# A change to a kernel

A Trainium2 kernel in raw Bass for eight cores. Each change is traced through the code before it is run; then its result is given, and at the end why.

## The inputs

From the reference program:

~~~python
D_MODEL = 1024
BATCH = 16
SEQ = 2048
DEPTH = 2
A_HEADS = 8
A_NOPE = 64
A_ROPE = 32
A_V = 64
A_Q_LORA = 256
A_KV_LORA = 128
ROPE_THETA = 10000.0
Q_BLOCK = 128
B_HEADS = 8
B_HEAD_DIM = 64
B_GROUPS = ((128, 1), (512, 4), (2048, 16))
C_HEADS = 8
C_KV_HEADS = 2
C_HEAD_DIM = 64
C_RADIUS = 128
N_BUCKETS = 32
MAX_DISTANCE = 1024
D_FF_DENSE = 2816
N_EXPERTS = 8
TOP_K = 2
D_FF_EXPERT = 3584
N_BRANCH = 3
EPS = 1e-6
NEG_INF = -1e30
A_COLS = A_Q_LORA + A_KV_LORA + A_ROPE
B_COLS = 3 * B_HEADS * B_HEAD_DIM
C_COLS = (C_HEADS + 2 * C_KV_HEADS) * C_HEAD_DIM
G_COLS = N_BRANCH * D_MODEL
IN_COLS = A_COLS + B_COLS + C_COLS + G_COLS
kernel_name = 'hybrid_gated_mla_dilated_swa_moe_encoder'
def setup_inputs(seed: int = 0) -> dict:
    key = jax.random.key(seed)
    ks = iter(jax.random.split(key, 32))
    n_dense = (DEPTH + 1) // 2
    n_moe = DEPTH // 2
    L = DEPTH
    def nrm(shape, scale):
        return jax.random.normal(next(ks), shape, jnp.float32) * scale
    def gain(shape):
        return 1.0 + nrm(shape, 0.05)
    return {
        'x': nrm((BATCH, SEQ, D_MODEL), 1.0),
        'norm1_g': gain((L, D_MODEL)),
        'w_in': nrm((L, D_MODEL, IN_COLS), D_MODEL ** -0.5),
        'q_norm_g': gain((L, A_Q_LORA)),
        'w_uq': nrm((L, A_Q_LORA, A_HEADS * (A_NOPE + A_ROPE)), A_Q_LORA ** -0.5),
        'kv_norm_g': gain((L, A_KV_LORA)),
        'w_ukv': nrm((L, A_KV_LORA, A_HEADS * (A_NOPE + A_V)), A_KV_LORA ** -0.5),
        'sink_logit': nrm((L, C_HEADS), 0.5),
        'rel_bias': nrm((N_BUCKETS, B_HEADS + C_HEADS), 0.5),
        'w_branch_a': nrm((L, A_HEADS * A_V, D_MODEL), (A_HEADS * A_V) ** -0.5),
        'w_branch_b': nrm((L, B_HEADS * B_HEAD_DIM, D_MODEL), (B_HEADS * B_HEAD_DIM) ** -0.5),
        'w_branch_c': nrm((L, C_HEADS * C_HEAD_DIM, D_MODEL), (C_HEADS * C_HEAD_DIM) ** -0.5),
        'w_out': nrm((L, D_MODEL, D_MODEL), D_MODEL ** -0.5),
        'norm2_g': gain((L, D_MODEL)),
        'ffn_w_gate': nrm((n_dense, D_MODEL, D_FF_DENSE), D_MODEL ** -0.5),
        'ffn_w_up': nrm((n_dense, D_MODEL, D_FF_DENSE), D_MODEL ** -0.5),
        'ffn_w_down': nrm((n_dense, D_FF_DENSE, D_MODEL), D_FF_DENSE ** -0.5),
        'router_w': nrm((n_moe, D_MODEL, N_EXPERTS), D_MODEL ** -0.5),
        'exp_w_gate': nrm((n_moe, N_EXPERTS, D_MODEL, D_FF_EXPERT), D_MODEL ** -0.5),
        'exp_w_up': nrm((n_moe, N_EXPERTS, D_MODEL, D_FF_EXPERT), D_MODEL ** -0.5),
        'exp_w_down': nrm((n_moe, N_EXPERTS, D_FF_EXPERT, D_MODEL), D_FF_EXPERT ** -0.5),
        'final_g': gain((D_MODEL,)),
    }
~~~

## The kernel

This version passes the check below. Parts that the changes do not touch are left out, as marked.

~~~python
import math
from contextlib import ExitStack
import numpy as np
import concourse.bass as bass
import concourse.mybir as mybir
from concourse.bass_utils import run_bass_kernel_spmd
F32 = mybir.dt.float32
BF16 = mybir.dt.bfloat16
I32 = mybir.dt.int32
AF = mybir.ActivationFunctionType
ALU = mybir.AluOpType
AX = mybir.AxisListType
S = 2048
D = 1024
KC = 8
NT = 4
TW = 512
# ... lines 18 to 20 left out
C0 = 1952
# ... lines 22 to 26 left out
GW = 2048
# ... lines 28 to 33 left out
NG = DFE // 512
# ... lines 35 to 45 left out
def _interval(ap):
# ... lines 47 to 50 left out
    lo = hi = ap.offset % ap.ap[0][0]
# ... lines 52 to 61 left out
class Prog:
# ... lines 63 to 78 left out
    def _new_sem(self, name):
        s = self.stack.enter_context(self.nc.semaphore(name))
        self.sems.append(s)
# ... lines 82 to 84 left out
        for (sp, lo, hi) in ivs:
# ... lines 86 to 137 left out
    def retire(self, groups):
        self.gen += 1
        for k in [k for k in self.state if k[0] in groups]:
            st = self.state.pop(k)
            for t in list(st[1]) + ([st[0]] if st[0] is not None else []):
                for (sp, lo, hi) in t[4]:
                    d = self.dead.setdefault(sp, {})
                    o = d.get((lo, hi, t[0]))
                    if o is None or o[1] < t[1]:
                        d[(lo, hi, t[0])] = t
    def op(self, eng, fn, reads=(), writes=(), aps=()):
        ivs = frozenset(v for v in map(_interval, aps) if v is not None)
        waits = self._deps(eng, reads, writes, ivs)
# ... lines 151 to 156 left out
        self.ops[eng].append((fn, waits, self.eng_sem[eng], 1))
        self._update(tok, reads, writes)
    def dma(self, eng, fn, slot, reads=(), writes=(), aps=()):
        ivs = frozenset(v for v in map(_interval, aps) if v is not None)
        waits = self._deps(eng, reads, writes, ivs)
        slot.count += 16
        tok = (slot.sem, slot.count, eng, True, ivs)
        self.ops[eng].append((fn, waits, slot.sem, 16))
        self._update(tok, reads, writes)
    def wait_all(self, eng, keys):
        waits = self._deps(eng, keys, ())
        self.ops[eng].append((None, waits, None, 0))
    def load_flags(self, aps, key):
        for eng in ENGS:
            waits = self._deps(eng, [key], ())
            for b, ap in aps:
                self.ops[eng].append((ap, waits, "flag", b))
# ... lines 174 to 222 left out
def _const_tables():
# ... lines 224 to 235 left out
    mult = np.zeros((16, 4, 512), np.float32)
# ... lines 237 to 240 left out
    mult = mult.reshape(16, GW)
    ident = np.eye(128, dtype=np.float32)
    return rope, oh, mult, ident
def build(nseq=NSEQ, dbg=None, stop=99, do_tables=True, xp=0, flags=()):
    nc = bass.Bass("TRN2", target_bir_lowering=False)
    def din(name, shape, dt=F32):
        return nc.dram_tensor(name, list(shape), dt, kind="ExternalInput").ap()
# ... lines 248 to 275 left out
    ebf_d = [nc.dram_tensor("ebf%d" % i, [NE * NG * 128, 4096], BF16, kind="Internal").ap() for i in range(3)]
# ... lines 277 to 280 left out
    gtab_d = nc.dram_tensor("gtab", [16, GW], BF16, kind="Internal").ap()
    tabb_d = nc.dram_tensor("tabb", [128, 8 * 640], BF16, kind="Internal").ap()
    tabc_d = nc.dram_tensor("tabc", [128, 8 * 384], BF16, kind="Internal").ap()
# ... lines 284 to 287 left out
    with ExitStack() as st:
        P = Prog(nc, st)
        def sb(name, shape, dt):
            return st.enter_context(nc.sbuf_tensor(name, list(shape), dt))
        xT = sb("xT", [128, KC, S], F32)
        hT = sb("hT", [128, KC, S], BF16)
        arena = sb("arena", [128, 49152], BF16)
        wx = sb("wx", [128, 7168], BF16)
# ... lines 296 to 303 left out
        psall = st.enter_context(nc.psum_tensor("ps", [128, 4096], F32))
        ps = [psall[:, i * 512:(i + 1) * 512] for i in range(8)]
        def cv(off, n, dt=BF16):
            if dt == BF16:
                return arena[:, off:off + n]
            return arena[:, off:off + 2 * n].bitcast(F32)
        slots = {}
        def slot(name):
            if name not in slots:
                slots[name] = Slot(P, name)
            return slots[name]
        PSK = [("PS", i) for i in range(8)]
        def mm(out, lhsT, rhs, start, stop, reads, writes):
            P.op("pe", lambda e: e.matmul(out, lhsT=lhsT, rhs=rhs, start=start, stop=stop), reads, writes, (lhsT, rhs))
        def tr(out, in_, reads, writes):
            P.op("pe", lambda e: e.transpose(out, in_, ident[:]), reads, writes, (in_,))
        def act(out, in_, func, reads, writes, scale=None, bias=None, accum=None):
            kw = {}
            if accum is not None:
                kw["accum_out"] = accum
            if scale is not None:
                kw["scale"] = scale
            if bias is not None:
                kw["bias"] = bias
            P.op("act", lambda e: e.activation(out=out, in_=in_, func=func, **kw), reads, writes, (out, in_) + ((accum,) if accum is not None else ()))
        def cp(eng, out, in_, reads, writes):
            if eng == "act":
                P.op("act", lambda e: e.activation(out=out, in_=in_, func=AF.Copy), reads, writes, (out, in_))
            else:
                P.op(eng, lambda e: e.tensor_copy(out=out, in_=in_), reads, writes, (out, in_))
        def tt(out, in0, in1, op, reads, writes, eng="dve"):
            P.op(eng, lambda e: e.tensor_tensor(out=out, in0=in0, in1=in1, op=op), reads, writes, (out, in0, in1))
# ... lines 336 to 348 left out
        def memset(eng, ap, val, writes):
            P.op(eng, lambda e: e.memset(ap, val), (), writes, (ap,))
        def dma(eng, out, in_, sl, reads, writes):
            P.dma(eng, lambda e: e.dma_start(out=out, in_=in_), sl, reads, writes, (out, in_))
# ... lines 353 to 361 left out
        def precast(n):
            for _ in range(n):
                if precast_todo:
                    w, r = precast_todo.pop(0)
                    src = exp_src[w][r * 128:(r + 1) * 128, :].rearrange("p (a c) -> (p a) c", c=2048)
                    dst = ebf_d[w][r * 128:(r + 1) * 128, :].rearrange("p (a c) -> (p a) c", c=2048)
# ... lines 368 to 381 left out
        U = 24576
# ... lines 383 to 387 left out
        R = U + 15872
# ... lines 389 to 426 left out
        def tables_load(h):
            for g, (w, off, back, at) in enumerate(TBG):
                row = (h + 8 * (g == 3)) * GW + g * 512 + 256
                src = bass.AP(gtab_d.tensor, row - back, [[1, 128], [1, w]])
                dma("sp", wx[:, at:at + w], src, slot("tbw%d" % g), [("D", "gtab", j) for j in range(4)], [("T", "tbw", g)])
        def tables_head(h):
            tbb = wx[:, 4640:5280]
            tbc = wx[:, 5280:5664]
            for g, (w, off, back, at) in enumerate(TBG):
                view = wx[:, at:at + w][:, w - 1::-1]
                out = tbc if g == 3 else tbb[:, off:off + w]
                if g == 0:
                    view = view.rearrange("p (a r) -> p r a", r=4)
                    out = out.rearrange("p (r a) -> p r a", r=4)
                cp("pool", out, view, [("T", "tbw", g)], [("T", "tb", g)])
            dma("sp", tabb_d[:, h * 640:(h + 1) * 640], tbb, slot("tabb"), [("T", "tb", g) for g in range(3)], [("D", "tabb", h)])
            dma("sp", tabc_d[:, h * 384:(h + 1) * 384], tbc, slot("tabc"), [("T", "tb", 3)], [("D", "tabc", h)])
        def attention(Q, K, V, scale, h, qkeys, kkeys, vkey, ychunk0, fillers=()):
# ... lines 445 to 448 left out
            fillers = list(fillers)
            nfill = len(fillers)
            steps = [(qt, k2) for qt in range(NT) for k2 in range(8)]
            queue = []
            done = 0
            def pv_one():
                b, k2, qt = queue.pop(0)
                ob = 4 + qt % 2
                for k in range(2):
                    mm(ps[ob][:, :], V[:, 2 * k2 + k, :], Pt[b][:, k * 512:(k + 1) * 512], k2 + k == 0, k2 == 7 and k == 1,
                       [("A", "Pt", b), vkey], [PSK[ob]])
                if k2 == 7:
                    qsl = slice(qt * TW, (qt + 1) * TW)
                    recip(rd[nr, :], ps[ob][dr, :], [PSK[ob]], [("W", "rd")])
                    tt(yT[nr, chunk, qsl], ps[ob][nr, :], rd[nr, :], ALU.mult, [PSK[ob], ("W", "rd")],
                       [("Y", chunk, qt, parity)] + YX)
            for si, (qt, k2) in enumerate(steps):
                b = si % 3
                s0 = 2 * (si % 2)
                for k in range(2):
                    kb = 2 * k2 + k
# ... lines 470 to 472 left out
                if si % 8 == 4 and h < 7:
                    P.wait_all("pool", [("A", "Pt", b)])
                    precast(1)
                queue.append((b, k2, qt))
                if len(queue) > 2:
                    pv_one()
                if done < nfill and done * len(steps) < (si + 1) * nfill:
                    fillers[done]()
                    done += 1
            while queue:
                pv_one()
        def early_a(l, part=None):
            rope = arena[:, 8192:12288].bitcast(F32)
            Wq = cv(R, 2048).rearrange("p (k h c) -> p k h c", k=2, h=8)
            Wkv = cv(R + 2048, 1024)
            Wa = cv(R + 3072, 3072).rearrange("p (k c) -> p k c", k=8)
            Wkpe = cv(R + 6144, 1024).rearrange("p (k c) -> p k c", k=8)
            Wvb = arena[:, 0:4096].rearrange("p (k c) -> p k c", k=8)
            win = w_in_d[l].rearrange("(k p) c -> p k c", p=128)
            if part != 1:
                dma("pool", Wa, win[:, :, 0:384], slot("Wa"), [], [("B", "Wa")])
                dma("pool", Wkpe[:, :, 0:96], win[:, :, 320:416], slot("Wkpe"), [], [("B", "Wkpe", 0)])
                dma("pool", Wkpe[:, :, 96:112], win[:, :, 400:416], slot("Wkpe"), [], [("B", "Wkpe", 1)])
                dma("pool", Wkpe[:, :, 112:128], win[:, :, 384:400], slot("Wkpe"), [], [("B", "Wkpe", 2)])
            if part != 0:
                dma("sp", rope, c_rope_d, slot("rope"), [], [("Y", "rope")])
                dma("pool", Wvb, win[:, :, B0 + 1024:B0 + 1536], slot("Wvb"), [], [("Y", "Wvb")])
                wuq = w_uq_d[l].rearrange("(k p) (h c) -> p k h c", p=128, h=8)
                for kc in range(2):
                    dma("pool", Wq[:, kc, :, 0:96], wuq[:, kc, :, :], slot("Wq%d" % kc), [], [("B", "Wq", 3 * kc + 0)])
# ... lines 503 to 509 stand in the diff
            sqA = arena[:, 18432:19968].rearrange("p (c t) -> p c t", c=3)
            sdA = arena[:, 19968:22016].bitcast(F32).rearrange("p (c t) -> p c t", c=2)
            kt1 = arena[:, 22016:23040].bitcast(F32)
            kt2 = arena[:, 23040:24064].bitcast(F32)
            Wq = cv(R, 2048).rearrange("p (k h c) -> p k h c", k=2, h=8)
            Wkv = cv(R + 2048, 1024)
            Wa = cv(R + 3072, 3072).rearrange("p (k c) -> p k c", k=8)
            Wkpe = cv(R + 6144, 1024).rearrange("p (k c) -> p k c", k=8)
            Wvb = arena[:, 0:4096].rearrange("p (k c) -> p k c", k=8)
            vst = [arena[:, 4096 + i * 768:4864 + i * 768] for i in range(2)]
            memset("pool", Vb[0][:, :, 64:128], 1.0, [("A", "V", 0)])
            memset("pool", Vb[1][:, :, 0:64], 1.0, [("A", "V", 1)])
            for i in range(2):
                memset("pool", vst[i].rearrange("p (q c) -> p q c", q=4)[:, :, 64:128], 1.0, [("Y", "vst1", i)])
            for t in range(NT):
                tsl = slice(t * TW, (t + 1) * TW)
                hk = [("H", kc, t) for kc in range(KC)]
                for c in range(3):
                    for kc in range(KC):
                        mm(ps[c][:, :], Wa[:, kc, c * 128:(c + 1) * 128], hT[:, kc, tsl], kc == 0, kc == KC - 1,
                           [("B", "Wa"), hk[kc]], [PSK[c]])
                for kc in range(KC):
                    mm(ps[3][:, :], Wkpe[:, kc, :], hT[:, kc, tsl], kc == 0, kc == KC - 1, [("B", "Wkpe", 0), ("B", "Wkpe", 1), ("B", "Wkpe", 2), hk[kc]], [PSK[3]])
                for c in range(3):
                    act(sqA[:, c, :], ps[c][:, :], AF.Square, [PSK[c]], [("Y", "sqA", c)])
# ... lines 535 to 561 left out
            def proj_chunks(h):
                hb = h % 2
                voff = 64 if hb else 0
                chunks = []
                def mk_t(t):
                    def f():
                        tsl = slice(t * TW, (t + 1) * TW)
                        for kc in range(2):
                            mm(ps[6][:, :], Wq[:, kc, h, :], qnT[:, kc, tsl], kc == 0, kc == 1,
                               [("B", "Wq", x) for x in range(3 * kc, 3 * kc + 3)] + [("Y", "qnT", kc, t)], [PSK[6]])
                        tt(Qb[hb][:, tsl], ps[6][:, :], rope[:, tsl], ALU.mult, [PSK[6], ("Y", "rope")], [("A", "Q", hb, t)])
                        mm(ps[7][0:64, :], Wkv[:, h * 128:h * 128 + 64], kvnT[:, tsl], True, True,
                           [("B", "Wkv"), ("Y", "kvnT", t)], [PSK[7]])
                        cp(EVAC, Kb[hb][0:64, tsl], ps[7][0:64, :], [PSK[7]], [("A", "K", hb, t)])
                    return f
                def mk_v(half):
                    def f():
                        bank = 6 + half
                        pv = ps[bank][:, :].rearrange("p (b c) -> p b c", b=8)
                        for j in range(8):
                            tb = half * 8 + j
                            mm(pv[:, j, :], kvnT[:, tb * 128:(tb + 1) * 128], Wkv[:, h * 128 + 64:h * 128 + 128], True, True,
                               [("B", "Wkv"), ("Y", "kvnT", tb // 4)], [PSK[bank]])
                        cp(EVAC, Vb[hb][:, half * 8:half * 8 + 8, voff:voff + 64], pv, [PSK[bank]], [("A", "V", hb)])
                    return f
                for t in range(NT):
                    chunks.append(mk_t(t))
                for half in range(2):
                    chunks.append(mk_v(half))
                return chunks
            for c in proj_chunks(0):
                c()
            if first:
# ... lines 595 to 608 stand in the diff
            tabs = [cv(20736 + i * 1280, 1280).rearrange("p (h c) -> p h c", h=2) for i in range(2)]
# ... lines 610 to 618 stand in the diff
                for w in range(2):
# ... lines 620 to 650 stand in the diff
                        units.append(mk(w, t))
                return units
# ... lines 653 to 661 stand in the diff
                    pv = []
# ... lines 663 to 669 stand in the diff
                        qk = []
                        pv = []
                        for k in range(2):
                            j = 2 * j2 + k
                            lo = max(0, 128 * j - 64)
                            hi = min(512, 128 * j + 192)
# ... lines 676 to 682 stand in the diff
                    pv = []
                    for k in range(2):
                        kb = 2 * k2 + k
                        a0 = 32 * kb - 16
                        lo = max(0, a0)
                        hi = min(512, a0 + 64)
                        qv = bass.AP(Q.tensor, Q[rows, 64 + a0:64 + a0 + 1].offset, [list(Q[rows, 0:1].ap[0]), [512, 4], [1, 64]])
# ... lines 690 to 696 stand in the diff
                nr = slice(64 * (h % 2), 64 * (h % 2) + 64)
                dr = slice(64 - 64 * (h % 2), 128 - 64 * (h % 2))
                chunk = 4 + h // 2
                for r in range(4):
                    rd_ = rdb[r % 2]
                    act(rd_[nr, :], ps[r][dr, :], AF.Ln, [PSK[r]], [("W", "rdb", r % 2)])
                    act(rd_[nr, :], rd_[nr, :], AF.Exp, [("W", "rdb", r % 2)], [("W", "rdb", r % 2)], scale=-1.0)
                    tt(yT[nr, chunk, r::4], ps[r][nr, :], rd_[nr, :], ALU.mult, [PSK[r], ("W", "rdb", r % 2)],
                       [("Y", chunk, r, h % 2)])
            queue = []
            def pv_one():
                h, b, pv, last = queue.pop(0)
                i = (h // 2) % 2
                for n_, (o, v, r, oc, pc, first) in enumerate(pv):
                    mm(ps[r][:, oc], v, Pb[b][:, pc], first, last and n_ >= len(pv) - 4,
# ... lines 712 to 723 stand in the diff
                    units = proj_units(h // 2 + 1)
                steps = head_steps(h)
# ... lines 726 to 732 stand in the diff
                    n += 1
                    for (oc, kk, qq) in qk:
                        mm(ps[sbk][:, oc], kk, qq, True, True, qkk, [PSK[sbk]])
                    act(Pb[b], ps[sbk][:, :], AF.Exp, [PSK[sbk]], [("A", "Pb", b)], scale=0.125)
                    pvw = Pb[b].rearrange("p (n c) -> p n c", n=nb)
                    tt(pvw, pvw, tab, ALU.mult, [("A", "Pb", b), ("Y", "tabs", i)], [("A", "Pb", b)])
                    queue.append((h, b, pv, si == len(steps) - 1))
# ... lines 740 to 766 stand in the diff
                    dma("pool", Wq[q % 2][:, :, w * 64:(w + 1) * 64], win[:, :, c0:c0 + 64], slot("Wcq%d_%d" % (q % 2, w)), [], [("A", "Wcq", q % 2, w)])
            def proj_q(q):
                i = q % 2
                def mk(t):
                    def f():
                        for kc in range(KC):
                            mm(ps[7][:, :], Wq[i][:, kc, :], hT[:, kc, t * TW:(t + 1) * TW], kc == 0, kc == KC - 1,
                               [("A", "Wcq", i, 0), ("A", "Wcq", i, 1), ("H", kc, t)], [PSK[7]])
                        cp("dve", Qc[i][:, 128 + t * TW:128 + (t + 1) * TW], ps[7][:, :], [PSK[7]], [("A", "Q", i, t)])
                    return f
# ... lines 777 to 787 stand in the diff
                        mm(ps[bank][:, j * 128:(j + 1) * 128], hT[:, kc, tb * 128:(tb + 1) * 128], Wkv[:, kc, 128:256], kc == 0, kc == KC - 1,
# ... lines 789 to 800 stand in the diff
                di = slice(64 - 64 * (h // 4), 128 - 64 * (h // 4))
                chunk = 8 + h // 2
                col = l * 8 + h
                rd_ = rdc[n % 2]
                rk = ("A", "rdc", n % 2)
                act(rd_[ni, :], ps[bank][di, :], AF.Ln, [PSK[bank], ("C", "esink")], [rk], bias=esink[di, col:col + 1])
                act(rd_[ni, :], rd_[ni, :], AF.Exp, [rk], [rk], scale=-1.0)
                tt(yT[nr, chunk, t * TW:(t + 1) * TW], ps[bank][ni, :], rd_[ni, :], ALU.mult, [PSK[bank], rk], [("Y", chunk, t, h % 2)])
            queue = []
            fin = [0]
            def pv_one():
                hi_, h, w, b, k2 = queue.pop(0)
                for k in range(2):
                    kb = 2 * k2 + k
                    segs = []
                    for qb in range(max(0, kb - 1), min(16, kb + 2)):
                        if segs and segs[-1][0] // 4 == qb // 4 and (qb <= kb or kb == 0):
                            segs[-1][1] = qb + 1
                        else:
                            segs.append([qb, qb + 1])
                    for (s0, s1) in segs:
                        st_ = kb == 0 or (kb % 4 == 3 and s0 == kb + 1)
                        bank = (hi_ * 4 + s0 // 4) % 3
                        c0 = (s0 % 4) * 128
                        p0 = k * 384 + (s0 - kb + 1) * 128
                        n_ = (s1 - s0) * 128
                        mm(ps[bank][:, c0:c0 + n_], Vc[:, kb, w * 64:w * 64 + 128], Pc[b][:, p0:p0 + n_], st_, kb == 15 or (kb % 4 == 0 and kb > 0 and s1 == kb),
                           [("A", "Pc", b), ("A", "V", kb // 4), ("A", "ones")], [PSK[bank]])
                    if kb % 4 == 0 and kb > 0 or kb == 15:
# ... lines 830 to 866 stand in the diff
            Wg = [wx[:, i * 2048:(i + 1) * 2048].rearrange("p (k c) -> p k c", k=8) for i in range(2)]
            Wbr = [wx[:, 4096 + i * 1024:4096 + (i + 1) * 1024].rearrange("p (k c) -> p k c", k=4) for i in range(2)]
            gsb = [wx[:, 6144 + i * 512:6144 + (i + 1) * 512] for i in range(2)]
            win = w_in_d[l].rearrange("(k p) c -> p k c", p=128)
            n = 0
            m = 0
            for cp in range(4):
                for b in range(3):
                    wi = n % 2
                    n += 1
                    col = G0 + b * 1024 + cp * 256
                    dma("pool", Wg[wi], win[:, :, col:col + 256], slot("Wg%d" % wi), [], [("W", "Wg", wi)])
                    wbr = w_br_d[b][l].rearrange("(k p) c -> p k c", p=128)
                    dma("pool", Wbr[wi], wbr[:, :, cp * 256:(cp + 1) * 256], slot("Wbr%d" % wi), [], [("W", "Wbr", wi)])
                    precast(1)
                    for cc in range(2):
                        c = 2 * cp + cc
                        csl = slice(cc * 128, (cc + 1) * 128)
                        for t in range(NT):
                            tsl = slice(t * TW, (t + 1) * TW)
# ... lines 887 to 889 left out
                            pb = ps[2 + gb]
                            for kc in range(KC):
                                mm(pg[:, :], Wg[wi][:, kc, csl], hT[:, kc, tsl], kc == 0, kc == KC - 1,
                                   [("W", "Wg", wi), ("H", kc, t)], [PSK[gb]])
# ... lines 894 to 1061 left out
        def park(s, t, stage):
# ... lines 1063 to 1091 left out
            if stage == 0:
                for j in range(4):
# ... lines 1094 to 1097 left out
                    for half in range(2):
                        bank = (2 * tb + half) % 4
                        pv = ps[bank][:, :].rearrange("p (k c) -> p k c", k=4)
# ... lines 1101 to 1158 left out
        def moe_blocks():
# ... lines 1160 to 1165 left out
            hb = hT[:].rearrange("p k s -> p (k s)")
# ... lines 1167 to 1178 left out
            B = 45056
# ... lines 1180 to 1223 left out
            def load_w(c):
                T, w = divmod(c, 2)
# ... lines 1226 to 1249 left out
            def transp(b):
                hi = b % 2
                for kc2 in range(4):
                    bank = 4 + kc2
                    pv = ps[bank][:, :].bitcast(BF16).rearrange("p (k c) -> p k c", k=2)
# ... lines 1255 to 1272 left out
            for b in range(NBLK):
                hi = b % 2
# ... lines 1275 to 1277 left out
                for g in range(NG):
                    T = b * NG + g
# ... lines 1280 to 1305 left out
                for tb in range(4):
# ... lines 1307 to 1319 left out
                    act(fss[xi], fss[xi], AF.Sqrt, [("M", "fss", xi), ("C", "cst")], [("M", "fss", xi)], scale=1.0 / D, bias=cst[:, 0:1])
                    recip(fss[xi], fss[xi], [("M", "fss", xi)], [("M", "fss", xi)])
                    stt(xrow[xi], osb[oi], fss[xi], gbc, ALU.mult, ALU.mult, ok + [("M", "fss", xi), ("M", "gbc")], [("M", "xrow", xi)])
# ... lines 1323 to 1326 left out
                if b >= NMIN - 1:
                    P.wait_all("sp", [("D", w, b, tb) for w in ("out", "xr") for tb in range(4)] + [("M", "WR", i) for i in range(7)]
                               + [("M", "hg", j) for j in range(4)] + [("M", "ent", i) for i in range(3)])
        def chain(gcol, base):
            waiting = []
            def post(t):
                if waiting:
                    norm_b(waiting.pop(), gcol, base, 2 + (t + 1) % 2)
                norm_a(t, gcol, base)
                waiting.append(t)
                if t == NT - 1:
                    norm_b(waiting.pop(), gcol, base, 2 + t % 2)
            return post
        for t in range(NT):
            load_xT(0, t, ("sp", "act"))
        early_a(0)
        first_norm = chain(0, TOP if False else 33792)
        for t in range(NT):
            first_norm(t)
# ... lines 1346 to 1359 stand in the diff
                    P.emit()
                    return nc
                gate_phase(l)
                if l == 0:
                    late = [out_norm(l, l * 16 + 8)]
                    P.retire(("G", "W", "Y"))
                    ffn_groups(ffn_wg_d[0], ffn_wu_d[0], ffn_wd_d[0], DFF, [0], late, chain(16, 33792))
                    fence()
                else:
                    out_park(l, s)
                    fence()
        moe_blocks()
        P.emit()
    return nc
class KeyList(tuple):
    pass
def _flat(keys):
    out = []
    for k in keys:
        if isinstance(k, KeyList):
            out.extend(k)
        else:
            out.append(k)
    return out
def _host_consts(inp):
    rope, oh, mult, ident = _const_tables()
# ... lines 1386 to 1435 left out
~~~

## The check

Each version is built for the chip and then run in the instruction-level simulator with its race detector on. The run must end, and the outputs must be finite and agree with the reference within bounds. A version can fail by a data race, a semaphore race, a deadlock, NaN or inf, wrong values, a read of memory that it has not written, or a refusal by the build. The simulator fills memory that was never written with NaN and refuses most reads of bytes that still belong to an earlier tile.

## Change 1, to the kernel above

~~~diff
--- before.py
+++ after.py
@@ -503,7 +503,7 @@
                     dma("pool", Wq[:, kc, :, 96:112], wuq[:, kc, :, 80:96], slot("Wq%d" % kc), [], [("B", "Wq", 3 * kc + 1)])
                     dma("pool", Wq[:, kc, :, 112:128], wuq[:, kc, :, 64:80], slot("Wq%d" % kc), [], [("B", "Wq", 3 * kc + 2)])
                 dma("pool", Wkv, w_ukv_d[l], slot("Wkv"), [], [("B", "Wkv")])
-        def mixer_a(l, first):
+        def mixer_a(l, first, ahead):
             rope = arena[:, 8192:12288].bitcast(F32)
             qnT = arena[:, 12288:16384].rearrange("p (c s) -> p c s", c=2)
             kvnT = arena[:, 16384:18432]
@@ -595,14 +595,17 @@
                 tables_first()
             for h in range(8):
                 hb = h % 2
+                extra = []
+                if h == 7:
+                    P.retire(("Y", "B", "T", "W"))
+                    extra = ahead()
                 if first:
                     tables_load(h)
                 attention(Qb[hb], Kb[hb], Vb[hb], 96.0 ** -0.5, h,
                           [("A", "Q", hb, t) for t in range(NT)],
                           [KeyList([("A", "K", hb, t), ("A", "Kpe", hb, t, 0), ("A", "Kpe", hb, t, 1)]) for t in range(NT)],
-                          ("A", "V", hb), 0, fillers=(proj_chunks(h + 1) if h + 1 < 8 else []) + ([lambda h=h: tables_head(h)] if first else []))
+                          ("A", "V", hb), 0, fillers=(proj_chunks(h + 1) if h + 1 < 8 else extra) + ([lambda h=h: tables_head(h)] if first else []))
         def mixer_b(l):
-            Vp = [cv(U + i * 9216, 9216).rearrange("p (o b c) -> p o b c", o=3, b=16) for i in range(2)]
             Kp = [cv(U + 18432 + i * 2048, 2048) for i in range(2)]
             Pb = [cv(U + 22528 + i * 512, 512) for i in range(4)]
             Qp = [cv(16384 + i * 2176, 2176) for i in range(2)]
@@ -610,9 +613,6 @@
             Wqk = [wx[:, i * 5120:i * 5120 + 2048].rearrange("p (k c) -> p k c", k=8) for i in range(2)]
             rdb = [wx[:, 2048 + i * 1024:3072 + i * 1024].bitcast(F32) for i in range(2)]
             win = w_in_d[l].rearrange("(k p) c -> p k c", p=128)
-            for i in range(2):
-                memset("pool", Qp[i][:, 0:64], 0.0, [("A", "Qz", i)])
-                memset("pool", Qp[i][:, 2112:2176], 0.0, [("A", "Qz", i)])
             vbk = [("D", "vb", tb) for tb in range(16)]
             def load_pair(pp):
                 i = pp % 2
@@ -620,31 +620,35 @@
                     c0 = B0 + w * 512 + pp * 128
                     dma("pool", Wqk[i][:, :, w * 128:(w + 1) * 128], win[:, :, c0:c0 + 128], slot("Wqk%d_%d" % (i, w)), [], [("W", "Wqk", i, w)])
                 dma("sp", tabs[i].rearrange("p h c -> p (h c)"), tabb_d[:, pp * 1280:(pp + 1) * 1280], slot("tabl%d" % i), [("D", "tabb", 2 * pp), ("D", "tabb", 2 * pp + 1)], [("Y", "tabs", i)])
-            def load_v(pp):
+            def vpos(pp, o, blk):
+                if pp == 0 and o > 0:
+                    return 7168 + o * 3072 + blk * 192
+                return U + (pp % 2) * 9216 + o * 3072 + blk * 192
+            def load_v(pp, os_):
                 i = pp % 2
-                for r in range(4):
-                    for o in range(3):
+                for o in os_:
+                    for r in range(4):
                         if o == 0:
                             src = bass.AP(vb_d.tensor, r * 512 * 768 + pp * 192, [[768, 128], [128 * 768, 4], [1, 192]])
                         elif o == 1:
                             src = bass.AP(vb_d.tensor, r * 768 + pp * 192, [[4 * 768, 128], [512 * 768, 4], [1, 192]])
                         else:
                             src = bass.AP(vb_d.tensor, r * 768 + pp * 192, [[16 * 768, 128], [4 * 768, 4], [1, 192]])
-                        dma("sp", Vp[i][:, o, r * 4:r * 4 + 4, :], src, slot("Vp%d_%d_%d" % (i, o, r)), vbk, [("A", "Vp", i, o, r)])
-            def proj_units(pp):
+                        dma("sp", cv(vpos(pp, o, 4 * r), 768).rearrange("p (b c) -> p b c", b=4), src, slot("Vp%d_%d_%d" % (i, o, r)), vbk, [("A", "Vp", i, o, r)])
+            def proj_units(pp, pb=(7, 7)):
                 i = pp % 2
                 units = []
                 def mk(w, t):
                     def f():
                         tsl = slice(t * TW, (t + 1) * TW)
                         for kc in range(KC):
-                            mm(ps[7][:, :], Wqk[i][:, kc, w * 128:(w + 1) * 128], hT[:, kc, tsl], kc == 0, kc == KC - 1,
-                               [("W", "Wqk", i, w), ("H", kc, t)], [PSK[7]])
+                            mm(ps[pb[w]][:, :], Wqk[i][:, kc, w * 128:(w + 1) * 128], hT[:, kc, tsl], kc == 0, kc == KC - 1,
+                               [("W", "Wqk", i, w), ("H", kc, t)], [PSK[pb[w]]])
                         if w == 0:
                             dst = Qp[i][:, 64:2112].rearrange("p (r a) -> p r a", r=4)[:, :, t * 128:(t + 1) * 128]
-                            cp("dve", dst, ps[7].rearrange("p (a r) -> p r a", r=4), [PSK[7]], [("A", "Q", i, t)])
+                            cp("dve", dst, ps[pb[w]].rearrange("p (a r) -> p r a", r=4), [PSK[pb[w]]], [("A", "bQ", i, t)])
                         else:
-                            cp("dve", Kp[i][:, tsl], ps[7], [PSK[7]], [("A", "K", i, t)])
+                            cp("dve", Kp[i][:, tsl], ps[pb[w]], [PSK[pb[w]]], [("A", "bK", i, t)])
                     return f
                 for t in range(NT):
                     for w in range(2):
@@ -653,9 +657,11 @@
             def head_steps(h):
                 i = (h // 2) % 2
                 rows = slice(64 * (h % 2), 64 * (h % 2) + 64)
-                vc = slice(64 * (h % 2), 64 * (h % 2) + 128)
+                def V(o, blk):
+                    at = vpos(h // 2, o, blk) + 64 * (h % 2)
+                    return arena[:, at:at + 128]
                 tab = tabs[i][:, h % 2, :]
-                Q, K, V = Qp[i], Kp[i], Vp[i]
+                Q, K = Qp[i], Kp[i]
                 steps = []
                 for r in range(4):
                     qk = []
@@ -663,7 +669,7 @@
                     for m in range(4):
                         c0 = r * 512 + m
                         qk.append((slice(m * 128, m * 128 + 128), K[rows, r + 4 * m:r + 4 * m + 2033:16], Q[rows, 64 + c0:64 + c0 + 509:4]))
-                        pv.append((2, V[:, 2, r * 4 + m, vc], r, slice(m, m + 509, 4), slice(m * 128, m * 128 + 128), m == 0))
+                        pv.append((2, V(2, r * 4 + m), r, slice(m, m + 509, 4), slice(m * 128, m * 128 + 128), m == 0))
                     steps.append((qk, tab[:, 512:640].unsqueeze(1).broadcast_to([128, 4, 128]), 4, pv))
                 for r in range(4):
                     for j2 in range(2):
@@ -676,7 +682,7 @@
                             p0 = k * 256 - (128 * j - 64)
                             q0 = 64 + r * 512 + 128 * j - 64
                             qk.append((slice(k * 256, k * 256 + 256), K[rows, 512 * j + r:512 * j + r + 509:4], Q[rows, q0:q0 + 256]))
-                            pv.append((1, V[:, 1, r * 4 + j, vc], r, slice(lo, hi), slice(p0 + lo, p0 + hi), False))
+                            pv.append((1, V(1, r * 4 + j), r, slice(lo, hi), slice(p0 + lo, p0 + hi), False))
                         steps.append((qk, tab[:, 256:512].unsqueeze(1).broadcast_to([128, 2, 256]), 2, pv))
                 for k2 in range(8):
                     qk = []
@@ -690,7 +696,7 @@
                         qk.append((slice(k * 256, k * 256 + 256), K[rows, kb * 128:(kb + 1) * 128], qv))
                         for r in range(4):
                             p0 = k * 256 + r * 64 - a0
-                            pv.append((0, V[:, 0, kb, vc], r, slice(lo, hi), slice(p0 + lo, p0 + hi), False))
+                            pv.append((0, V(0, kb), r, slice(lo, hi), slice(p0 + lo, p0 + hi), False))
                     steps.append((qk, tab[:, 0:256].unsqueeze(1).broadcast_to([128, 2, 256]), 2, pv))
                 return steps
             def finalize(h):
@@ -712,12 +718,22 @@
                        [("A", "Pb", b)] + [("A", "Vp", i, o, x) for x in range(4)], [PSK[r]])
                 if last:
                     finalize(h)
-            load_pair(0)
-            load_v(0)
-            for f in proj_units(0):
-                f()
-            n = 0
-            for h in range(8):
+            def pre():
+                load_pair(0)
+                for i in range(2):
+                    memset("pool", Qp[i][:, 0:64], 0.0, [("A", "bQz", i)])
+                    memset("pool", Qp[i][:, 2112:2176], 0.0, [("A", "bQz", i)])
+                load_v(0, (2, 1))
+                return proj_units(0, (6, 7))
+            def main(ahead):
+                load_v(0, (0,))
+                n = 0
+                units = []
+                for h in range(8):
+                    n, units = head(h, n, units, ahead)
+                while queue:
+                    pv_one()
+            def head(h, n, units, ahead):
                 i = (h // 2) % 2
                 if h % 2 == 0 and h < 6:
                     load_pair(h // 2 + 1)
@@ -726,7 +742,7 @@
                 mine = units[:4] if h % 2 == 0 else units[4:]
                 if h >= 6:
                     mine = []
-                qkk = [("A", "Q", i, t) for t in range(NT)] + [("A", "K", i, t) for t in range(NT)] + [("A", "Qz", i)]
+                qkk = [("A", "bQ", i, t) for t in range(NT)] + [("A", "bK", i, t) for t in range(NT)] + [("A", "bQz", i)]
                 for si, (qk, tab, nb, pv) in enumerate(steps):
                     b = n % 4
                     sbk = 4 + n % 3
@@ -740,27 +756,27 @@
                     if len(queue) > 3:
                         pv_one()
                     if si == 4 and h % 2 == 0 and h < 6:
-                        load_v(h // 2 + 1)
+                        load_v(h // 2 + 1, (2, 1, 0))
+                    if h == 6 and si == 4:
+                        P.retire(("A", "Y", "W"))
+                        units = ahead()
+                    if h >= 6 and units and si in (7, 9, 11, 13, 15, 17, 19) + ((1, 3, 5) if h == 7 else ()):
+                        units.pop(0)()
                     if mine and si in (2, 4, 9, 14):
                         mine.pop(0)()
-            while queue:
-                pv_one()
+                return n, units
+            return pre, main
         def mixer_c(l):
             Vc = cv(U, 3072).rearrange("p (b c) -> p b c", b=16)
             Kc = cv(U + 3072, 2048)
-            Qc = [cv(U + 5120 + i * 2304, 2304) for i in range(2)]
+            Qc = [cv(U + 5120 + i * 15360, 2304) for i in range(2)]
             Pc = [cv(U + 9728 + i * 768, 768) for i in range(4)]
-            tabs = cv(U + 12800, 3072).rearrange("p (h c) -> p h c", h=8)
+            heads = [q + 4 * w for q in range(4) for w in range(2)]
+            tabs = {h: cv(U + (7424 if n < 4 else 12800) + (n % 4) * 384, 384) for n, h in enumerate(heads)}
             rdc = [cv(U + 15872 + i * 1024, 512, F32) for i in range(2)]
-            Wkv = cv(U + 17920, 2048).rearrange("p (k c) -> p k c", k=8)
-            Wq = [cv(U + 19968 + i * 1024, 1024).rearrange("p (k c) -> p k c", k=8) for i in range(2)]
+            Wkv = cv(U + 18432, 2048).rearrange("p (k c) -> p k c", k=8)
+            Wq = [wx[:, i * 1024:(i + 1) * 1024].rearrange("p (k c) -> p k c", k=8) for i in range(2)]
             win = w_in_d[l].rearrange("(k p) c -> p k c", p=128)
-            memset("pool", Vc[:, :, 64:128], 1.0, [("A", "ones")])
-            for i in range(2):
-                memset("pool", Qc[i][:, 0:128], 0.0, [("A", "Qz", i)])
-                memset("pool", Qc[i][:, 2176:2304], 0.0, [("A", "Qz", i)])
-            dma("act", cv(U + 12800, 3072), tabc_d, slot("tabl"), [("D", "tabc", h) for h in range(8)], [("A", "tabs")])
-            dma("pool", Wkv, win[:, :, C0 + 512:C0 + 768], slot("Wkvc"), [], [("A", "Wkvc")])
             def load_q(q):
                 for w in range(2):
                     c0 = C0 + (q + 4 * w) * 64
@@ -777,11 +793,11 @@
                 return [mk(t) for t in range(NT)]
             def mk_k(t):
                 for kc in range(KC):
-                    mm(ps[6][:, :], Wkv[:, kc, 0:128], hT[:, kc, t * TW:(t + 1) * TW], kc == 0, kc == KC - 1,
-                       [("A", "Wkvc"), ("H", kc, t)], [PSK[6]])
-                cp("act", Kc[:, t * TW:(t + 1) * TW], ps[6][:, :], [PSK[6]], [("A", "K", t)])
+                    mm(ps[7][:, :], Wkv[:, kc, 0:128], hT[:, kc, t * TW:(t + 1) * TW], kc == 0, kc == KC - 1,
+                       [("A", "Wkvc"), ("H", kc, t)], [PSK[7]])
+                cp("act", Kc[:, t * TW:(t + 1) * TW], ps[7][:, :], [PSK[7]], [("A", "K", t)])
             def mk_v(b4):
-                bank = 4 + b4 % 2
+                bank = 7
                 for j in range(4):
                     tb = 4 * b4 + j
                     for kc in range(KC):
@@ -789,12 +805,24 @@
                            [("A", "Wkvc"), ("H", kc, b4)], [PSK[bank]])
                 cp("act", Vc[:, b4 * 4:b4 * 4 + 4, :].rearrange("p b (x c) -> p b x c", x=3)[:, :, 0::2, :],
                    ps[bank].rearrange("p (b w c) -> p b w c", b=4, w=2), [PSK[bank]], [("A", "V", b4)])
-            load_q(0)
-            q0 = proj_q(0)
-            for t in range(NT):
-                mk_k(t)
-                q0[t]()
-                mk_v(t)
+            def load_tabs(ns):
+                for n in ns:
+                    h = heads[n]
+                    dma("sp", tabs[h], tabc_d[:, h * 384:(h + 1) * 384], slot("tabl%d" % n), [("D", "tabc", h)], [("A", "tabs", h)])
+            def pads(i):
+                memset("pool", Qc[i][:, 0:128], 0.0, [("A", "cQz", i)])
+                memset("pool", Qc[i][:, 2176:2304], 0.0, [("A", "cQz", i)])
+            def pre():
+                dma("pool", Wkv, win[:, :, C0 + 512:C0 + 768], slot("Wkvc"), [], [("A", "Wkvc")])
+                load_q(0)
+                load_tabs(range(4))
+                memset("pool", Vc[:, :, 64:128], 1.0, [("A", "ones")])
+                pads(0)
+                q0 = proj_q(0)
+                units = []
+                for t in range(NT):
+                    units += [lambda t=t: mk_k(t), q0[t], lambda t=t: mk_v(t)]
+                return units
             def finalize(h, t, bank, n):
                 nr = slice(64 * (h % 2), 64 * (h % 2) + 64)
                 ni = slice(64 * (h // 4), 64 * (h // 4) + 64)
@@ -830,37 +858,41 @@
                         t = (kb - 1) // 4
                         finalize(h, t, (hi_ * 4 + t) % 3, fin[0])
                         fin[0] += 1
-            n = 0
-            hi_ = 0
-            for q in range(4):
-                i = q % 2
-                units = []
-                if q < 3:
-                    load_q(q + 1)
-                    units = proj_q(q + 1)
-                for w in range(2):
-                    h = q + 4 * w
-                    rows = slice(64 * w, 64 * w + 64)
-                    for k2 in range(8):
-                        b = n % 4
-                        sbk = 3 + 2 * (n % 2)
-                        n += 1
-                        for k in range(2):
-                            kb = 2 * k2 + k
-                            mm(ps[sbk + k][:, 0:384], Kc[rows, kb * 128:(kb + 1) * 128], Qc[i][rows, kb * 128:kb * 128 + 384], True, True,
-                               [("A", "K", kb // 4), ("A", "Qz", i)] + [("A", "Q", i, t) for t in range(NT)], [PSK[sbk + k]])
-                        sv = psall[:, sbk * 512:(sbk + 2) * 512].rearrange("p (k c) -> p k c", k=2)[:, :, 0:384]
-                        pvw = Pc[b].rearrange("p (k c) -> p k c", k=2)
-                        act(pvw, sv, AF.Exp, [PSK[sbk], PSK[sbk + 1]], [("A", "Pc", b)], scale=0.125)
-                        tt(pvw, pvw, tabs[:, h, :].unsqueeze(1).broadcast_to([128, 2, 384]), ALU.mult, [("A", "Pc", b), ("A", "tabs")], [("A", "Pc", b)])
-                        queue.append((hi_, h, w, b, k2))
-                        if len(queue) > 2:
-                            pv_one()
-                        if k2 in (3, 7) and units:
-                            units.pop(0)()
-                    hi_ += 1
-            while queue:
-                pv_one()
+            def main():
+                load_tabs(range(4, 8))
+                pads(1)
+                n = 0
+                hi_ = 0
+                for q in range(4):
+                    i = q % 2
+                    units = []
+                    if q < 3:
+                        load_q(q + 1)
+                        units = proj_q(q + 1)
+                    for w in range(2):
+                        h = q + 4 * w
+                        rows = slice(64 * w, 64 * w + 64)
+                        for k2 in range(8):
+                            b = n % 4
+                            sbk = 3 + 2 * (n % 2)
+                            n += 1
+                            for k in range(2):
+                                kb = 2 * k2 + k
+                                mm(ps[sbk + k][:, 0:384], Kc[rows, kb * 128:(kb + 1) * 128], Qc[i][rows, kb * 128:kb * 128 + 384], True, True,
+                                   [("A", "K", kb // 4), ("A", "cQz", i)] + [("A", "Q", i, t) for t in range(NT)], [PSK[sbk + k]])
+                            sv = psall[:, sbk * 512:(sbk + 2) * 512].rearrange("p (k c) -> p k c", k=2)[:, :, 0:384]
+                            pvw = Pc[b].rearrange("p (k c) -> p k c", k=2)
+                            act(pvw, sv, AF.Exp, [PSK[sbk], PSK[sbk + 1]], [("A", "Pc", b)], scale=0.125)
+                            tt(pvw, pvw, tabs[h].unsqueeze(1).broadcast_to([128, 2, 384]), ALU.mult, [("A", "Pc", b), ("A", "tabs", h)], [("A", "Pc", b)])
+                            queue.append((hi_, h, w, b, k2))
+                            if len(queue) > 2:
+                                pv_one()
+                            if k2 in (3, 7) and units:
+                                units.pop(0)()
+                        hi_ += 1
+                while queue:
+                    pv_one()
+            return pre, main
         def gate_phase(l):
             merged = cv(U, 16384).rearrange("p (c s) -> p c s", c=8)
             mtemp = cv(U + 16384, 4096, F32).rearrange("p (c s) -> p c s", c=2)
@@ -1346,14 +1378,17 @@
         fence()
         for s in range(nseq):
             for l in range(NL):
-                mixer_a(l, s == 0 and l == 0)
+                b_pre, b_main = mixer_b(l)
+                c_pre, c_main = mixer_c(l)
+                mixer_a(l, s == 0 and l == 0, b_pre)
                 fence()
                 P.retire(("W", "T"))
-                mixer_b(l)
+                b_main(c_pre)
                 fence()
                 P.retire(("W",))
-                mixer_c(l)
+                c_main()
                 fence()
+                P.retire(("W",))
                 if dbg == ("y", s, l):
                     dma("sp", dbg_d, arena[:, 0:24576], slot("dbg"), [("Y", "dump")], [("D", "dbg")])
                     P.wait_all("sp", [("D", "dbg")])
~~~

### Trace

1. Hunks in order.
   - `mixer_a` takes `ahead`. At h=7 it retires Y, B, T and W, calls `ahead()`, and uses the result as fillers.
   - `mixer_b`: `Vp` becomes `vpos`; the `Qp` pads move to `pre`; `load_v` takes a list of o; `proj_units` takes banks; keys become `bQ`, `bK`, `bQz`; the body splits into `pre`, `main` and `head`. At h=6, si=4 it retires A, Y and W and calls `c_pre`.
   - `mixer_c`: `Qc[1]`, `tabs`, `Wkv` and `Wq` move; `mk_k` and `mk_v` use bank 7; table slots become `tabl%d`; the body splits into `pre` and `main`.
   - The driver wires the pieces together and adds `P.retire(("W",))` after `c_main`.

2. Does `b_pre` write over data that head 7 of A still reads? V for pair 0, o=1 goes to 10240..13312 and o=2 to 13312..16384. `Qp` takes 16384..20736, and `tabs[0]` 20736..22016. These lie on rope, qnT, kvnT and scratch. Their last readers are `proj_chunks(7)`, run as fillers of h=6: 6 fillers over 32 steps all run. Y is retired before `ahead()`, so those tokens become dead intervals, and `dma` and `cp` pass their APs. `Kp[0]` is U+18432..20480 on `Wkv`/`Wa`, group B, also retired. The bookkeeping in `_deps` and `_update` is left out.

3. Do the filler banks collide? Attention scores use `s0 = 2 * (si % 2)`, two banks each, so 0..3; outputs use 4 and 5. The new units use (6, 7), under PSK keys. Closed.

4. `wx[0:2048]` takes `Wqk[0]` while `tables_load(7)` follows. The tbb and tbc areas are 4640..5664. The `at` values in `TBG` and the place of `rd` are left out, so nothing is concluded there.

5. Do finalizes of B overwrite pair 0's V? Heads 0 and 1 write chunk 4, columns 8192..10240. V starts at 10240. Head 2 writes chunk 5 only after its own PSUM sums; those matmuls follow head 1's on PE, and the Trainium skill's TensorE page says matmuls complete in program order. Waiting on the later one covers the earlier reads.

6. Fillers of C in B: heads have 4+8+8 = 20 steps. Head 6 can pop at si 7,9,...,19, seven times; head 7 at 1,3,...,19, ten times. There are 4×3 = 12 units, so all run. At h=6 no pop precedes si=4, so the old pair-3 list is not run twice. Bank 7 is free, since scores use 4..6 and outputs 0..3.

7. Memory of `c_pre` at h=6, si=4. The queue then holds head 6 entries 2, 3 and 4, and head 5 is fully popped. Live from U up are Vp for i=1 at U+9216..18432, `Kp[1]` at U+20480..22528, and Pb above it. `c_pre` writes Vc U..3072, Kc to 5120, `Qc[0]` to 7424, tabs n<4 to 8960, Wkv U+18432..20480, and `wx[0:1024]`. None is live. `Qc[1]` at U+20480..22784 and tabs n≥4 are touched only in `main`, after the fence.

8. The retire removes keys still needed by pending `pv_one` calls, such as ("A","Pb",b). `mm` passes `(lhsT, rhs)` and `tt` passes all three APs, so the dead intervals carry the dependence. PS keys are not retired.

9. Semaphores: does any slot name now serve two streams? B loads tables with `slot("tabl%d" % i)`, i = 0 or 1. C formerly used `slot("tabl")`; now `load_tabs` uses `slot("tabl%d" % n)`, n = 0..7. `slot()` returns the same object for the same name, so `tabl0` and `tabl1` are shared. `P.dma` adds 16 to the count and adds no wait on the slot's previous DMA.

10. Trace `tabl0`. B's last use is pair 2, loaded at h=2 and read by DVE in heads 4 and 5. C's n=0 load writes U+7424..7808, inside the old Vp[0] o=2 area U+6144..9216, last read by PE in head 5. Those PE reads follow DVE products that had waited for `tabl0`. The earlier increment is ordered before the new DMA.

11. Trace `tabl1` on the first sequence and layer. Pair 1 brings it to 16, loaded at h=0. Pair 3 is loaded at h=4 (`load_pair(3)`, i=1) and brings it to 32. Its first consumer is DVE's `tt` in head 6, si=0, which waits for 32. `c_pre` then issues n=1 on sp, bringing it to 48, into U+7808..8192.

12. What holds that new DMA back? Its key ("A","tabs",4) is new; ("D","tabc",4) was written in `mixer_a`. The newest dead intervals at U+7808..8192 are Vp[0] o=2, r=2: its loads and PE reads. The o=2 steps are the first four of a head, so the last such reads are the early pops of head 5. Neither they nor anything they wait for touches pair 3's table. Between the two `tabl1` DMAs sp issues only V loads of pair 3, whose completion sp need not await, and the other table load. Python position at h=6, si=4 imposes no order between engines.

13. Hence the pair-3 table DMA and C's n=1 DMA may both be in flight on one semaphore at 16. The Trainium skill's DMA page says each participating engine posts its own +1, that DMAs from one issuing engine do not complete in FIFO order, and that two DMAs sharing a semaphore in flight can pass a wait early. DVE's wait for 32 in head 6 can be met by increments of either. Could the passing `slot("Wkpe")` pattern excuse this? There the matmul reads all three keys and so waits for the final count, whereas here the middle count 32 is waited for.

14. Remaining places. `Wcq` uses its own slots, and `Vp%d_%d_%d` reuse follows PE reads of the same buffer. Gate weights over C's `Wq` in wx come after a fence. The names `cQz` and `bQz` are written before their reads. Y keys retired early are still found by interval in later matmuls.

15. Weighing: banks, memory and filler counts close on the printed lines. The one opening is `tabl1`, shared by pair 3 of B and n=1 of C with no wait between. In time the older load will usually have landed, so values would likely be right, but the order is missing on every build and a detector working on order should report it. The hidden dependence code leaves some doubt. The forecast is a semaphore race.

Verdict before the run: it fails with a semaphore race (chance of passing: 35 in 100).

### Result

The version failed with a semaphore race.

~~~text
SemaphoreRace: DVE (I-62758) waits for semaphore $156 s_tabl1 >= 32, which can be met by SP (I-79527) (incremented it to 32) and also by SP (I-79560) (incremented it to 48): on hardware the wait may pass after either.
~~~

## Trying a fix

Steps 9 to 13 found it: `s_tabl1` gets SP's pair-3 table load (count 32, DVE's wait in head 6) and C's n=1 load (count 48), unordered. C's table loads need slots of their own; renaming all eight separates both shared names and keeps the prefetch.

~~~diff
--- before.py
+++ after.py
@@ -809,5 +809,5 @@
                 for n in ns:
                     h = heads[n]
-                    dma("sp", tabs[h], tabc_d[:, h * 384:(h + 1) * 384], slot("tabl%d" % n), [("D", "tabc", h)], [("A", "tabs", h)])
+                    dma("sp", tabs[h], tabc_d[:, h * 384:(h + 1) * 384], slot("tabcl%d" % n), [("D", "tabc", h)], [("A", "tabs", h)])
             def pads(i):
                 memset("pool", Qc[i][:, 0:128], 0.0, [("A", "cQz", i)])
~~~

With the new names, `tabl1` counts only B's loads, whose reuse follows DVE's products of the earlier pair, and each C table slot is used once per layer. The patch needs two more semaphores, ten instead of eight, which likely fit. The main risk is a second fault hidden by the first, in the left-out dependence code or the places of `TBG` and `rd` in `wx`. Chance of passing: 77 in 100.

The patched version failed with a data race.

~~~text
RaceCondition: Single-core race (core 0)
READ(arena) without proper synchronization with prior op WRITE(arena) which is Pool instruction #97, but this READ is only synchronized with Pool instructions through #86.
Prior Instruction I-74852 :  PL Memset out=[dt.bfloat16@arena_set+29696:[[49152, 128], [1, 128]]] mode=Const constant=0  update:S[e_pool]++1
Current Instruction I-4003 :  PE Matmult out=[dt.float32@ps_set+1536:[[4096, 128], [1, 384]]] in=[dt.bfloat16@arena_set+29696:[[49152, 64], [1, 384]], dt.bfloat16@arena_set+27648:[[49152, 64], [1, 128]]] start_tensor_calc=True stop_tensor_calc=True tile_size=(64, 128) tile_position=(0, 0)  update:S[e_pe]++1
~~~

### A second try, on top of the first

The first fault is gone: the run names no semaphore, and a fault it hid now shows. Arena offset 29696 is U+5120, so Pool #97 is `pads(0)`'s first memset, `Qc[0][:, 0:128]`; PE's first score matmul of C (bank 3) reads it, synchronized only through #86. Both memsets write `("A", "cQz", i)`, which likely keeps only the second as last writer. `retire` copies just `st[0]` and the readers into `dead`, so the interval of columns 0 to 128 is lost. The likely retirer of A is the left-out `fence()`, which now stands between `pre` and `main`; the change moved `pads(0)` ahead of it. Each memset needs a key of its own, read by the matmuls. `bQz` has the same slip and is mended too.

~~~diff
--- before.py
+++ after.py
@@ -722,6 +722,6 @@
                 load_pair(0)
                 for i in range(2):
-                    memset("pool", Qp[i][:, 0:64], 0.0, [("A", "bQz", i)])
-                    memset("pool", Qp[i][:, 2112:2176], 0.0, [("A", "bQz", i)])
+                    memset("pool", Qp[i][:, 0:64], 0.0, [("A", "bQz", i, 0)])
+                    memset("pool", Qp[i][:, 2112:2176], 0.0, [("A", "bQz", i, 1)])
                 load_v(0, (2, 1))
                 return proj_units(0, (6, 7))
@@ -743,5 +743,5 @@
                 if h >= 6:
                     mine = []
-                qkk = [("A", "bQ", i, t) for t in range(NT)] + [("A", "bK", i, t) for t in range(NT)] + [("A", "bQz", i)]
+                qkk = [("A", "bQ", i, t) for t in range(NT)] + [("A", "bK", i, t) for t in range(NT)] + [("A", "bQz", i, 0), ("A", "bQz", i, 1)]
                 for si, (qk, tab, nb, pv) in enumerate(steps):
                     b = n % 4
@@ -811,6 +811,6 @@
                     dma("sp", tabs[h], tabc_d[:, h * 384:(h + 1) * 384], slot("tabcl%d" % n), [("D", "tabc", h)], [("A", "tabs", h)])
             def pads(i):
-                memset("pool", Qc[i][:, 0:128], 0.0, [("A", "cQz", i)])
-                memset("pool", Qc[i][:, 2176:2304], 0.0, [("A", "cQz", i)])
+                memset("pool", Qc[i][:, 0:128], 0.0, [("A", "cQz", i, 0)])
+                memset("pool", Qc[i][:, 2176:2304], 0.0, [("A", "cQz", i, 1)])
             def pre():
                 dma("pool", Wkv, win[:, :, C0 + 512:C0 + 768], slot("Wkvc"), [], [("A", "Wkvc")])
@@ -880,5 +880,5 @@
                                 kb = 2 * k2 + k
                                 mm(ps[sbk + k][:, 0:384], Kc[rows, kb * 128:(kb + 1) * 128], Qc[i][rows, kb * 128:kb * 128 + 384], True, True,
-                                   [("A", "K", kb // 4), ("A", "cQz", i)] + [("A", "Q", i, t) for t in range(NT)], [PSK[sbk + k]])
+                               [("A", "K", kb // 4), ("A", "cQz", i, 0), ("A", "cQz", i, 1)] + [("A", "Q", i, t) for t in range(NT)], [PSK[sbk + k]])
                             sv = psall[:, sbk * 512:(sbk + 2) * 512].rearrange("p (k c) -> p k c", k=2)[:, :, 0:384]
                             pvw = Pc[b].rearrange("p (k c) -> p k c", k=2)
~~~

Each pad memset now stays the last writer of its own key, so `retire` keeps both intervals and the matmul that reads columns 0 to 384 finds the first one. The other tiles written in `pre` have one writer per printed key. No semaphore or space is added. The risk lies in the left-out `fence()`, `_deps` and `_update`, where another loss across a retire could still show later in C or in the next layer. Chance of passing: 77 in 100.

The patched version passed the check.

The run confirms that separate table slots and one key per pad memset together clear both messages; the patched version was not run on a chip. The patch cures both faults in the simulator and gives up no overlap. That `_update` keeps only the last writer, and that `fence()` retires group A, were guesses at left-out lines. No message named `bQz`, and no run tested its hunk alone, so its need is not proven.

## Why change 1 failed

Two rules decide the case. An increment that a wait does not count, where it could meet the wait in place of one that the wait counts, must be ordered after the wait, or after the increments that the wait counts: the Trainium skill's DMA page says that the SDMA engines finish independently, so two DMAs in flight on one semaphore can fill a count early. Before the change C loaded its tables on a slot of its own, `slot("tabl")`.

The second rule concerns keys. `retire` hands on only what a key's state still holds, so two writes to different bytes under one key need not both survive it. Before the change C's pads were written inside `mixer_c`, after the fence and the retire that followed B, and `mixer_c` printed no retire between them and their readers.

A chip is exposed to the first fault too: DVE could multiply by stale table bytes. How often the timing allows this was not run.

The trace in hindsight. The forecast was right, and by the real cause. Steps 11 to 13 decided it, and their counts hold. Step 10 correctly clears `tabl0`, because head 5's products come after DVE's wait on that table.

The trace missed the second fault, which the first one hid. Step 14 notes that `bQz` and `cQz` are written before their reads. That is true but not enough, since a retire can stand between the two. Step 8 takes it that dead intervals carry every dependence on a retired key; that needs every write's interval to be still in the key's state.

Step 2's count, "6 fillers over 32 steps", does not hold on the first pass: `tables_head` is appended there, so head 6 has 7. All 7 still run, and its conclusion stands.

Step 14 also gives a false reason for the `Vp%d_%d_%d` slots. For o=1 and o=2, `vpos` puts pair 0 at 10240..16384 and pair 2 in U, so pair 2's load reuses pair 0's slot but not its buffer. The order holds all the same: pair 2's load writes the keys `("A", "Vp", 0, o, r)` that PE's matmuls of heads 0 and 1 read. It also comes through the sp queue: `load_pair(2)` stands before `load_v(2, ...)` there, and its table load must wait for head 1's products. Those reuse `Pb` buffers only after PE matmuls that come later in the PE queue than the waits on pair 0's V.

Steps 2 and 8 rested on the left-out `_deps` and `_update`, and step 4 on the left-out `TBG` and `rd`. The patched version keeps these overlaps and early retires and passes, which settles those doubts for the simulator only.

To carry over. When a phase's loads are hoisted into the preceding phase, list every semaphore slot name that both phases form from a pattern, and check that the later DMA is ordered after the waits on the earlier one's count, or after the increments that those waits count. Ordering through the destination bytes gives this only where the earlier accesses of those bytes themselves come after those waits or increments, as with `tabl0`. List also every retire or fence that now falls between a hoisted write and its reader. Where there is one, check that the key's state still holds every write that the reader needs; a key of its own for each write of different bytes ensures it here.
